# A change to a kernel

A Trainium2 kernel in Tile for eight cores. Each change is traced through the code before it is run; then its result is given, and at the end why.

## The inputs

From the reference program:

~~~python
D_MODEL = 1024
BATCH = 1
SEQ = 512
DEPTH = 1
CHUNK = 64
D_MIX = D_MODEL
D_A = D_MIX // 2
D_B = D_MIX - D_A
H_A = 8
DH_A = D_A // H_A
H_B = 8
DH_B = D_B // H_B
SGU_BLOCK = 128
Q_BLOCK = 128
D_FF = 2816
N_SUB = 3
OFF_Z_A = 0
OFF_Q = 2 * D_A
OFF_K = OFF_Q + D_B
OFF_V = OFF_K + D_B
OFF_F = OFF_V + D_B
N_IN = OFF_F + H_B
EPS = 1e-6
NEG_INF = -1e30
kernel_name = 'hybrid_sgu_fox_macaron_block'
_first_inputs = setup_float32
_narrow_inputs = setup_float32
_drawn_inputs = setup_float32
def setup_float32(seed: int = 0) -> dict:
    key = jax.random.key(0)
    ks = jax.random.split(key, 20)
    f32 = jnp.float32
    n = lambda k, shape, s: jax.random.normal(k, shape, f32) * s
    return {
        'x': n(ks[0], (BATCH, SEQ, D_MODEL), 1.0),
        'c': n(ks[1], (BATCH, D_MODEL), 1.0),
        'w_ada': n(ks[2], (DEPTH, D_MODEL, N_SUB * 3 * D_MODEL), 0.1 * D_MODEL ** -0.5),
        'b_ada': n(ks[3], (DEPTH, N_SUB * 3 * D_MODEL), 0.01),
        'norm_pre_g': 1.0 + n(ks[4], (DEPTH, N_SUB, D_MODEL), 0.02),
        'norm_post_g': 1.0 + n(ks[5], (DEPTH, N_SUB, D_MODEL), 0.02),
        'ffn_w_gate': n(ks[6], (DEPTH, 2, D_MODEL, D_FF), D_MODEL ** -0.5),
        'ffn_w_up': n(ks[7], (DEPTH, 2, D_MODEL, D_FF), D_MODEL ** -0.5),
        'ffn_w_down': n(ks[8], (DEPTH, 2, D_FF, D_MODEL), D_FF ** -0.5),
        'w_in': n(ks[9], (DEPTH, D_MODEL, N_IN), D_MODEL ** -0.5),
        'sgu_ln_g': 1.0 + n(ks[10], (DEPTH, D_A), 0.02),
        'sgu_ln_b': n(ks[11], (DEPTH, D_A), 0.02),
        'sgu_w': n(ks[12], (DEPTH, H_A, SGU_BLOCK, SGU_BLOCK), SGU_BLOCK ** -0.5),
        'sgu_b': 1.0 + n(ks[13], (DEPTH, H_A, SGU_BLOCK), 0.02),
        'fox_b_f': 2.0 + n(ks[14], (DEPTH, H_B), 0.5),
        'gnorm_a_g': 1.0 + n(ks[15], (DEPTH, D_A), 0.02),
        'gnorm_b_g': 1.0 + n(ks[16], (DEPTH, D_B), 0.02),
        'w_out': n(ks[17], (DEPTH, D_MIX, D_MODEL), D_MIX ** -0.5),
    }
def setup_float32(seed=0):
    import zlib
    import numpy as np
    out = dict(_first_inputs(seed))
    spreads = {}
    factors = {'norm_post_g': 2.973,
     'sgu_ln_g': 8.0,
     'sgu_ln_b': 8.0,
     'sgu_b': 7.465,
     'gnorm_a_g': 5.815,
     'gnorm_b_g': 5.674}
    for name, (base, spread) in spreads.items():
        noise = np.random.default_rng([zlib.crc32(name.encode()), seed]).standard_normal(out[name].shape)
        drawn = base * np.exp(spread * noise) if base else spread * noise
        out[name] = __import__('jax').numpy.asarray(drawn.astype(out[name].dtype))
    for name, factor in factors.items():
        out[name] = (out[name] * factor).astype(out[name].dtype)
    return out
def setup_float32(seed=0):
    out = dict(_narrow_inputs(seed))
    wider = {'sgu_ln_g': 6.95, 'sgu_ln_b': 6.8, 'sgu_b': 6.5, 'gnorm_a_g': 4.9, 'gnorm_b_g': 4.91}
    for name, times in wider.items():
        mean = out[name].mean()
        out[name] = (mean + times * (out[name] - mean)).astype(out[name].dtype)
    return out
def setup_float32(seed=0):
    import zlib
    import numpy as np
    out = dict(_drawn_inputs(seed))
    spreads = {}
    factors = {}
    for name, (base, spread) in spreads.items():
        noise = np.random.default_rng([zlib.crc32(name.encode()), seed]).standard_normal(out[name].shape)
        drawn = base * np.exp(spread * noise) if base else spread * noise
        out[name] = __import__('jax').numpy.asarray(drawn.astype(out[name].dtype))
    for name, factor in factors.items():
        out[name] = (out[name] * factor).astype(out[name].dtype)
    return out
def setup_inputs():
    return {k: jnp.asarray(v).astype(jnp.bfloat16) for k, v in setup_float32(0).items()}
~~~

## The kernel

This version passes the check below. Parts that the changes do not touch are left out, as marked.

~~~python
from concourse import mybir, dve_ops
import concourse.bass as bass
AF = mybir.ActivationFunctionType
OP = mybir.AluOpType
AX = mybir.AxisListType
BF = mybir.dt.bfloat16
F32 = mybir.dt.float32
ALL = ("core_a", "core_b", "hbm")
GRP = [list(range(8))]
EPS = 1e-6
NCH = 4
WB = 4
CT = 512 // NCH
OWN = CT // 8
NT = CT // 128
FW = OWN * 8
DG = 512 // CT
INFO = mybir.DependencyInfo(mybir.DependencyClass.Sync, mybir.DependencyReason.DATA)
LAT = 0.16
PRIO = 0.12
DNB = 3
PACE = 1.0
WARM = 9.0
WARM_N = 384
def input_shard_spec():
    return {
        "c": (None, ALL),
        "w_ada": (None, ALL, None),
        "ffn_w_gate": (None, None, None, ALL),
        "ffn_w_up": (None, None, None, ALL),
        "ffn_w_down": (None, None, ALL, None),
        "sgu_ln_g": (None, ALL),
        "sgu_ln_b": (None, ALL),
        "sgu_w": (None, ALL, None, None),
        "sgu_b": (None, ALL, None),
        "fox_b_f": (None, ALL),
    }
class Ev:
    def __init__(self):
        self.t = None
    def set(self, t):
        self.t = t
class Engine:
    def __init__(self, eng, order):
        self.eng, self.order = eng, order
    def __getattr__(self, name):
        fn = getattr(self.eng, name)
        def call(*a, **k):
            r = fn(*a, **k)
            self.order.last = r
            return r
        return call
class Bank:
    def __init__(self):
        self.t, self.eng, self.live = 0.0, None, 0.0
class Order:
    def __init__(self, banks):
        self.free = {"PE": 0.0, "ACT": 0.0, "DVE": 0.0, "POOL": 0.0, "DMA": 1.2}
        self.banks = {k: [Bank() for _ in range(n)] for k, n in banks.items()}
        self.tasks = []
        self.log = []
        self.last = self.idle = None
        self.cols = {}
    def spawn(self, gen, prio, t=0.0):
        task = [gen, prio, t, None]
        task[3] = next(gen, None)
        if task[3] is not None:
            self.tasks.append(task)
    def release(self, pool, bank, t):
        bank.live = t
        self.banks[pool].append(bank)
    def start_of(self, task):
        gen, prio, ready, req = task
        if isinstance(req, Ev):
            return None if req.t is None else max(ready, req.t)
        if isinstance(req, str):
            return max(ready, min(k.live for k in self.banks[req])) if self.banks[req] else None
        s = max(req[2] if len(req) > 2 and req[2] is not None else ready, self.free[req[0]])
        if len(req) > 3 and req[3] is not None and req[3].eng != req[0]:
            s = max(s, req[3].t + LAT)
        return s
# ... lines 82 to 126 left out
    def before(self, t):
        best = None
        for e, i in self.log:
            if e <= t and (best is None or e > best[0]):
                best = (e, i)
        return best and best[1]
def dc(n):
    return 0.07 + 0.00104 * n
def ac(n):
    return 0.07 + 0.0008 * n
def mm(n):
    return max(n, 64) * 0.000515
def kernel(tc, ins, outs):
    nc = tc.nc
    od = Order({"gu": 4, "dn": DNB})
    PE, ACT, DVE = Engine(nc.tensor, od), Engine(nc.scalar, od), Engine(nc.vector, od)
    POOL, SP = nc.gpsimd, nc.sync
    out = outs[0]
    spawn, release = od.spawn, od.release
    from contextlib import ExitStack
    with ExitStack() as es:
        cp = es.enter_context(tc.sbuf_pool(name="const", bufs=1))
        wp = es.enter_context(tc.sbuf_pool(name="work", bufs=WB))
        w1 = es.enter_context(tc.sbuf_pool(name="work1", bufs=1))
        ps_gu = es.enter_context(tc.psum_pool(name="psgu", bufs=4))
        ps_dn = es.enter_context(tc.psum_pool(name="psdn", bufs=DNB))
        ps_st = es.enter_context(tc.psum_pool(name="psst", bufs=1))
        es.enter_context(tc.manual_schedule())
        nc.scalar.preload_act_table_set("natural_log_exp_and_others")
        cT = cp.tile([128, 1], BF, name="cT")
        wada = cp.tile([128, 9216], BF, name="wada")
        vecn = cp.tile([128, 128], BF, name="vecn")
        vecm = cp.tile([32, 128], BF, name="vecm")
        xn = [cp.tile([128, 1024], BF, name=f"xn{t}") for t in range(4)]
        wg = [cp.tile([128, 8, 352], BF, name=f"wg{s}") for s in range(2)]
        wu = [cp.tile([128, 8, 352], BF, name=f"wu{s}") for s in range(2)]
        wd = [cp.tile([128, 3, 1024], BF, name=f"wd{s}") for s in range(2)]
        xo = cp.tile([64, 1024], BF, name="xo")
        win = cp.tile([128, 8, 321], BF, name="win")
        wsn = cp.tile([128, 128], BF, name="wsn")
        lng = cp.tile([128, 64], BF, name="lng")
        lnb = cp.tile([128, 64], BF, name="lnb")
        sgub = cp.tile([1, 128], BF, name="sgub")
        bfb = cp.tile([128, 1], BF, name="bfb")
        wout = cp.tile([128, 8, 1024], BF, name="wout")
        wsT = cp.tile([128, 128], BF, name="wsT")
        hT0 = [cp.tile([128, 8, CT], BF, name=f"hT0_{ch}") for ch in range(NCH)]
        vecT = cp.tile([128, 128], F32, name="vecT")
        gnT = cp.tile([128, 8], F32, name="gnT")
        mods = cp.tile([128, 72], F32, name="mods")
        Ssc = [cp.tile([128, 8], F32, name=f"S{s}") for s in range(3)]
        Gsc = [cp.tile([128, 8], F32, name=f"G{s}") for s in range(3)]
        scb = cp.tile([128, 1], BF, name="scb")
        NST = 128 // OWN
        stfull = ps_st.tile([128, 512], F32, name="st")
        stbank = stfull[:, 0:NST * OWN].rearrange("p (n c) -> p n c", c=OWN)
        stn = [0]
        stk = Bank()
        FT = [(0, 128), (128, 128), (256, 96)]
        FG = [(0, 1, 2)] if NT == 1 else [(0, 1), (2,)]
        pid_ = []
        def pid():
            if not pid_:
                pid_.append(SP.partition_id())
            return pid_[0]
        loaded = {}
        def gu_load(w, key, s, k0, k1):
            return lambda e: e.dma_start(out=w[s][:, k0:k1, :], in_=ins[key][0, s, k0 * 128:k1 * 128, :].rearrange("(k p) f -> p k f", p=128))
        def d_load(s, part):
            if part < 2:
                return lambda e: e.dma_start(out=wd[s][:, part, :], in_=ins["ffn_w_down"][0, s, part * 128:part * 128 + 128, :])
            return lambda e: e.dma_start(out=wd[s][0:96, 2, :], in_=ins["ffn_w_down"][0, s, 256:352, :])
        def x_load(t):
            return lambda e: e.dma_start(out=xn[t][:], in_=ins["x"][0, t * 128:(t + 1) * 128, :])
        def ada_load(a, b):
            return lambda e: e.dma_start(out=wada[:, a:b], in_=ins["w_ada"][0, :, a:b])
        def win_load(j, off, w=64):
            return lambda e: e.dma_start(out=win[:, :, j * 64:j * 64 + w], in_=ins["w_in"][0][:, bass.ds(pid() * w + off, w)].rearrange("(k p) f -> p k f", p=128))
        def wout_load(q, p0, r0):
            return lambda e: e.dma_start(out=wout[p0:p0 + 64, q:q + 2, :], in_=ins["w_out"][0, r0 + q * 64:r0 + (q + 2) * 64, :].rearrange("(r c) d -> c r d", c=64))
        def row(dst, src):
            return lambda e: e.dma_start(out=dst, in_=src)
        def xo_load(e):
            src = ins["x"][0].rearrange("(n s c) d -> n s c d", n=NCH, s=8)
            return e.dma_start(out=xo[:], in_=src[:, bass.ds(pid(), 1), :, :].rearrange("n o c d -> n (o c) d"))
        loads = [
            ("x0", x_load(0), 0.76),
            ("c", row(cT[:], ins["c"][0, :].rearrange("(p o) -> p o", o=1)), 0.06),
            ("x1", x_load(1), 0.76),
            ("ada_a", ada_load(0, 2048), 1.56),
            ("vecn0", row(vecn[0:72, :], ins["b_ada"][0, :].rearrange("(r c) -> r c", c=128)), 0.1),
            ("vecn", row(vecn[72:96, :], ins["norm_pre_g"][0].rearrange("s (r c) -> (s r) c", c=128)), 0.03),
            ("g0a", gu_load(wg, "ffn_w_gate", 0, 0, 4), 1.09),
            ("g0b", gu_load(wg, "ffn_w_gate", 0, 4, 8), 1.09),
            ("vecm0", row(vecm[0:24, :], ins["norm_post_g"][0].rearrange("s (r c) -> (s r) c", c=128)), 0.03),
            ("vecm1", row(vecm[24:32, 0:64], ins["gnorm_b_g"][0, :].rearrange("(r c) -> r c", c=64)), 0.01),
            ("vecm", row(vecm[24:32, 64:128], ins["gnorm_a_g"][0, :].rearrange("(r c) -> r c", c=64)), 0.01),
            ("u0a", gu_load(wu, "ffn_w_up", 0, 0, 4), 1.09),
            ("u0b", gu_load(wu, "ffn_w_up", 0, 4, 8), 1.09),
            ("x2", x_load(2), 0.79),
# ... lines 227 to 234 left out
            ("wq", win_load(0, 1024), 0.73), ("wu", win_load(1, 0), 0.73), ("wk", win_load(2, 1536), 0.73),
            ("bfb", row(bfb[:], ins["fox_b_f"][0:1, :].to_broadcast([128, 1])), 0.06),
            ("lng", row(lng[:], ins["sgu_ln_g"][0:1, :].to_broadcast([128, 64])), 0.09),
            ("lnb", row(lnb[:], ins["sgu_ln_b"][0:1, :].to_broadcast([128, 64])), 0.09),
            ("wsn", row(wsn[:], ins["sgu_w"][0, 0]), 0.18),
            ("sgub", row(sgub[:], ins["sgu_b"][0]), 0.01),
            ("ada_c0", ada_load(5632, 7424), 1.39),
            ("ada_c", ada_load(7424, 9216), 1.39),
        ]
        loads += [(f"wo{q}_{p0}", wout_load(q, p0, r0), 0.79) for q in range(0, 8, 2) for p0, r0 in ((64, 0), (0, 512))]
        for nm, w, key in (("g1", wg, "ffn_w_gate"), ("u1", wu, "ffn_w_up")):
            loads += [(nm + ("b" if q == 3 else str(q)), gu_load(w, key, 1, 2 * q, 2 * q + 2), 0.55) for q in range(4)]
        loads += [("d1a", d_load(1, 0), 0.8), ("d1b", d_load(1, 1), 0.8), ("d1", d_load(1, 2), 0.6)]
        for nm, _, _ in loads:
            loaded[nm] = Ev()
        def loader():
            queued, paced = 0.0, False
            for nm, fn, cost in loads:
# ... lines 253 to 258 left out
                early = nm in ("c", "vecn0", "vecn")
                ld = fn(nc.scalar if early else SP)
                if t - cost > 6.3:
                    i = od.before(t - cost - 1.3)
                    if i is not None:
                        tc.add_manual_dep(ld.ins, i.ins.name, INFO, reason="load order")
                loaded[nm].set(t + 1.25)
        def keep_warm():
            while od.free["PE"] < WARM:
                yield "PE", mm(WARM_N), 0.0
                PE.matmul(stfull[:, 128:512], ident[:], wfill[:], start=True, stop=True)
        ident = cp.tile([128, 128], BF, name="ident")
        ones = cp.tile([1, 128], BF, name="ones")
        c10 = cp.tile([128, 128], BF, name="c10")
        blk = cp.tile([128, 128], BF, name="blk")
        maskn = cp.tile([128, 128], BF, name="maskn")
        tri = cp.tile([128, 128], F32, name="tri")
        onesf = cp.tile([128, 128], F32, name="onesf")
        epsf = cp.tile([128, 1], F32, name="epsf")
        nc.vector.memset(epsf[:], EPS)
        nc.vector.memset(onesf[:], 1.0)
        wfill = cp.tile([128, 384], BF, name="wfill")
        nc.vector.memset(wfill[:], 0.0)
        POOL.memset(ident[:], 0.0)
        POOL.affine_select(ident[:], ident[:], [[-1, 128]], OP.not_equal, 1.0, base=0, channel_multiplier=1)
        POOL.memset(maskn[:], 0.0)
        POOL.affine_select(maskn[:], maskn[:], [[-1, 128]], OP.is_ge, -1e30, base=0, channel_multiplier=1)
        POOL.affine_select(tri[:], onesf[:], [[1, 128]], OP.is_ge, 0.0, base=0, channel_multiplier=-1)
        nc.vector.memset(ones[:], 1.0)
        nc.vector.memset(c10[:], 2.0 ** -10)
        nc.vector.memset(blk[:], 0.0)
        nc.vector.memset(blk[0:64, 0:64], 2.0 ** -9)
        nc.vector.memset(blk[64:128, 64:128], 2.0 ** -9)
        od.free.update({"DVE": 1.4, "ACT": 1.6, "POOL": 1.6, "PE": 1.0})
        def rsqrt(v, n, tag, scale=1.0, bank=None):
            l = wp.tile([128, n], F32, name=f"rl{tag}")
            r = wp.tile([128, n], F32, name=f"rr{tag}")
            yield "ACT", ac(n) + 0.1, None, bank
            ACT.activation(l[:], v, AF.Ln, scale=scale, bias=epsf[:, 0:1])
            yield "ACT", ac(n)
            ACT.activation(r[:], l[:], AF.Exp, scale=-0.5)
            return r
        def sigmoid(o, x, n, scale=1.0, t=None, bank=None):
            yield "ACT", ac(n), t, bank
            ACT.activation(o, x, AF.Exp, scale=-scale)
            yield "ACT", ac(n) + 0.04
            ACT.activation(o, o, AF.Ln, bias=1.0)
            yield "ACT", ac(n) + 0.04
            ACT.activation(o, o, AF.Exp, scale=-1.0)
        def transfer(wire):
            t = yield "POOL", 0.12
            od.free["POOL"] += 0.65
            s = max(od.free["DMA"], t + 0.35)
            od.free["DMA"] = s + wire
            return s + wire + 0.45
        def gather(every, mine, pattern, stream, a2a=False):
            with tc.collective(replica_groups=GRP, shared_outs=[every], sems=1, stream=stream) as cc:
                if a2a:
                    k = cc.remote_dma_broadcast_einops(every, mine, remote_sem=cc.sems[0], rearrange=pattern)
                else:
                    k = cc.remote_dma_broadcast_einops(every, mine, remote_sem=cc.sems[0], repeat=pattern)
                cc.wait_inc(cc.sems[0], k, acquire=[every])
        def bc_tok(v8):
            return v8.unsqueeze(2).to_broadcast([128, 8, OWN])
        def bc_dt(r):
            return r.unsqueeze(1).to_broadcast([128, 8, OWN])
        def colsum(sq, lhs):
            yield "PE", 8 * mm(OWN), None, stk
            st = stbank[:, stn[0] % NST, :]
            stn[0] += 1
            for dt in range(8):
                PE.matmul(st, lhs[:], sq[:, dt, :], start=dt == 0, stop=dt == 7)
            return st
        got = {k: Ev() for k in ("scb", "vecT", "vecT2", "S0", "G0", "GS", "x0", "wsT")}
        def silu_c():
            yield loaded["c"]
            th = wp.tile([128, 1], F32, name="th_c")
            yield from sigmoid(th[:], cT[:], 1, 1.0, loaded["c"].t)
            t = yield "DVE", 0.08
            DVE.tensor_mul(scb[:], th[:], cT[:])
            got["scb"].set(t + LAT)
        def vec_a():
            yield loaded["vecn"]
            bk = yield "dn"
            vps = ps_dn.tile([128, 128], BF, name="dn")
            yield "PE", 0.07
            PE.transpose(vps[:, 0:96], vecn[0:96, :], ident[0:96, 0:96])
            t = yield "DVE", 0.17
            DVE.tensor_copy(vecT[:, 0:96], vps[:, 0:96])
            release("dn", bk, t)
            got["vecT"].set(t + LAT)
        def vec_b():
            yield loaded["vecm"]
            bk = yield "dn"
            vps = ps_dn.tile([128, 32], BF, name="dn")
            yield "PE", 0.07
            PE.transpose(vps[:], vecm[:], ident[0:32, 0:32])
            yield "DVE", 0.1
            DVE.tensor_copy(vecT[:, 96:120], vps[:, 0:24])
            t = yield "DVE", 0.1
            DVE.tensor_copy(gnT[:], vps[:, 24:32])
            release("dn", bk, t)
            got["vecT2"].set(t + LAT)
        def ada(b0, b1, tag, ld, step=14):
            n = b1 - b0
            yield got["scb"]
            yield loaded[ld]
            bk = yield "dn"
            mp = ps_dn.tile([128, n], F32, name="dn")
            for c0 in range(b0, b1, step):
                yield "PE", 0.026 * min(step, b1 - c0)
                for b in range(c0, min(c0 + step, b1)):
                    PE.matmul(mp[:, b - b0:b - b0 + 1], wada[:, b * 128:(b + 1) * 128], scb[:], start=True, stop=True)
            mine = cp.tile([128, n], F32, name=f"adam{tag}")
            allm = cp.tile([128, 8, n], F32, name=f"adaa{tag}")
            t = yield "DVE", dc(n)
            DVE.tensor_copy(mine[:], mp[:])
            release("dn", bk, t)
            t = yield from transfer(0.011 * n)
            gather(allm[:], mine[:], "R p f -> S p R f", "ada" + tag)
            yield got["vecT"]
            yield "DVE", dc(8 * n), t
            DVE.tensor_reduce(mods[:, b0:b1], allm[:].rearrange("p r f -> p f r"), AX.X, OP.add)
            yield "DVE", dc(n)
            DVE.tensor_add(mods[:, b0:b1], mods[:, b0:b1], vecT[:, b0:b1])
        def mod_scale(s):
            c0 = (s * 3 + 1) * 8
            DVE.scalar_tensor_tensor(Ssc[s][:], mods[:, c0:c0 + 8], 1.0, vecT[:, 72 + 8 * s:80 + 8 * s], OP.add, OP.mult)
        def mod_gate(s):
            c0 = (s * 3 + 2) * 8
            DVE.scalar_tensor_tensor(Gsc[s][:], mods[:, c0:c0 + 8], 1.0, vecT[:, 96 + 8 * s:104 + 8 * s], OP.add, OP.mult)
        def shift(s):
            return mods[:, s * 24:s * 24 + 8]
        def ada_a():
            yield from ada(0, 16, "a", "ada_a", 16)
            t = yield "DVE", 0.08
            mod_scale(0)
            got["S0"].set(t + LAT)
        def ada_b():
            yield from ada(16, 44, "b", "ada_b")
            yield got["vecT2"]
            yield "DVE", 0.08
            mod_gate(0)
            t = yield "DVE", 0.08
            mod_scale(1)
            got["G0"].set(t + LAT)
        def ada_c():
            yield from ada(44, 72, "c", "ada_c")
            yield "DVE", 0.08
            mod_gate(1)
            yield "DVE", 0.08
            mod_scale(2)
            t = yield "DVE", 0.08
            mod_gate(2)
            got["GS"].set(t + LAT)
        h_ready = {}
        rhs_of = {}
        for ch in range(NCH):
# ... lines 417 to 420 left out
        def x_in(t):
            a = xn[t]
            ssq = wp.tile([128, 1], F32, name="ssq")
            yield loaded[f"x{t}"]
            if t % 2 == 0:
                j0 = w1.tile([128, 1024], BF, name="junk0")
                yield "ACT", 0.95
                ACT.activation(j0[:], a[:], AF.Square, accum_out=ssq[:])
            else:
                j1 = w1.tile([128, 1024], BF, name="junk1")
# ... lines 431 to 436 left out
            for half in ((0, 1, 2, 3, 4), (5, 6, 7)):
                bk = yield "gu"
                tp = ps_gu.tile([128, len(half), 128], BF, name="gu")
# ... lines 440 to 463 left out
        def x_own():
            yield loaded["xo"]
            bk = yield "dn"
            xop = ps_dn.tile([128, 8, 64], BF, name="dn")
            yield "PE", 0.4
            for dt in range(8):
                PE.transpose(xop[:, dt, :], xo[:, dt * 128:(dt + 1) * 128], ident[0:64, 0:64])
            x0 = cp.tile([128, NCH, 8, OWN], F32, name="x0")
            t = yield "DVE", dc(512)
            DVE.tensor_copy(x0[:], xop[:].rearrange("p t (n c) -> p n t c", c=OWN))
            release("dn", bk, t)
            for ch in range(NCH):
                xcur[(0, ch)] = x0[:, ch]
            got["x0"].set(t + LAT)
        def ws_prep():
            yield loaded["wsn"]
            bk = yield "dn"
            wps = ps_dn.tile([128, 128], BF, name="dn")
            yield "PE", 0.07
            PE.transpose(wps[:], wsn[:], ident[:])
            yield "DVE", 0.2
            DVE.tensor_copy(wsT[:], wps[:])
            t = yield "DVE", 0.08
            DVE.memset(wsT[64:128, 0:64], 0.0)
            release("dn", bk, t)
            got["wsT"].set(t + LAT)
        recvs = {(w, ch): Ev() for w in range(2) for ch in range(NCH)}
        recv_t = {}
        def ffn(s, ch, prio):
            w = s // 2
            actT = wp.tile([128, 3, CT], BF, name="actT")
            for e in h_ready[(s, ch)]:
# ... lines 496 to 498 left out
            def act(i0, n_ft, ft, g, u, kg, ku, t0, ev_u, left, ev):
                n = n_ft * CT
                fm = FT[ft][1]
                th = wp.tile([128, n_ft, CT], F32, name=f"th{fm}")
                gt = wp.tile([128, n_ft, CT], F32, name=f"gt{fm}")
                yield from sigmoid(th[0:fm], g[0:fm, i0:i0 + n_ft], n, 1.0, t0, kg)
                tg = yield "DVE", dc(n), None, kg
                DVE.tensor_mul(gt[0:fm], th[0:fm], g[0:fm, i0:i0 + n_ft])
                yield ev_u
                t = yield "DVE", dc(n), None, ku
                DVE.tensor_mul(actT[0:fm, ft:ft + n_ft, :], gt[0:fm], u[0:fm, i0:i0 + n_ft])
                left[0] -= 1
                if not left[0]:
                    release("gu", kg, tg)
                    release("gu", ku, t)
                ev.set(t + LAT)
            for grp in FG:
                kg = yield "gu"
                ku = yield "gu"
                g = ps_gu.tile([128, len(grp), CT], F32, name="gu")
                u = ps_gu.tile([128, len(grp), CT], F32, name="gu")
# ... lines 520 to 527 left out
                for j in range(2):
                    yield loaded["gu"[j] + f"{w}b"]
                    for i, ft in enumerate(grp):
                        f0, fm = FT[ft]
                        t = yield "PE", 8 * mm(CT), 0.0, (kg, ku)[j]
                        for k in range(8):
                            PE.matmul((g, u)[j][0:fm, i, :], (wg, wu)[j][w][:, k, f0:f0 + fm], rhs(k), start=k == 0, stop=k == 7)
                    if j == 0:
                        for i0, n_ft, ft in subs:
                            ev = Ev()
                            done.append(ev)
                            spawn(act(i0, n_ft, ft, g, u, kg, ku, t + LAT, ev_u, left, ev), prio - 1, t + LAT)
                    else:
                        ev_u.set(t + LAT)
            part = wp.tile([128, 8, 8, OWN], BF, name="part")
            recv = wp.tile([128, 8, FW], BF, name="recv")
            for e in done:
                yield e
            yield loaded[f"d{w}"]
            outs_ = []
            def evac(g, dn, bk, t0, ev):
                o = part[:, :, g * DG:(g + 1) * DG, :].rearrange("p s t c -> p t s c")
                i = dn[:].rearrange("p t (s c) -> p t s c", c=OWN)
                if od.free["ACT"] <= od.free["DVE"]:
                    t = yield "ACT", ac(512), t0, bk
                    ACT.activation(o, i, AF.Copy)
                else:
                    t = yield "DVE", dc(512), t0, bk
                    DVE.tensor_copy(o, i)
                release("dn", bk, t)
                ev.set(t + LAT)
            for g in range(8 // DG):
                bk = yield "dn"
                dn = ps_dn.tile([128, DG, CT], F32, name="dn")
                for j in range(DG):
                    dt = g * DG + j
                    t = yield "PE", 3 * mm(CT), 0.0, bk
                    for ft, (f0, fm) in enumerate(FT):
                        PE.matmul(dn[:, j, :], wd[w][0:fm, ft, dt * 128:(dt + 1) * 128], actT[0:fm, ft, :], start=ft == 0, stop=ft == 2)
                ev = Ev()
                outs_.append(ev)
                spawn(evac(g, dn, bk, t + LAT, ev), 0, t + LAT)
            for e in outs_:
                yield e
            t = yield from transfer(0.0057 * CT)
            gather(recv[:], part[:].rearrange("p s t c -> p s (t c)"), "R p S f -> S p R f", ch, a2a=True)
            recv_t[(w, ch)] = recv
            recvs[(w, ch)].set(t)
        ys = {ch: Ev() for ch in range(NCH)}
        def exchange(s, ch):
            if s == 1:
                yield ys[ch]
                yield got["GS"]
                t0 = ys[ch].t
                y, bk = ys[ch].y
            else:
                yield recvs[(s // 2, ch)]
                if s == 0:
                    yield got["x0"]
                    yield got["G0"]
                bk = yield "dn"
                y = ps_dn.tile([128, 8, OWN], F32, name="dn")
                t0 = yield "PE", 8 * mm(CT), None, bk
                for r in range(8):
                    PE.matmul(y[:].rearrange("p t c -> p (t c)"), ident[:], recv_t[(s // 2, ch)][:, r, :], start=r == 0, stop=r == 7)
                t0 += LAT
            x = xcur[(s, ch)]
            half = 1.0 if s == 1 else 0.5
            sq = wp.tile([128, 8, OWN], BF, name="sq")
            yG = wp.tile([128, 8, OWN], F32, name="yG")
            ts = yield "ACT", ac(CT), t0, bk
            ACT.activation(sq[:], y[:], AF.Square)
            def scaled():
                te = yield "DVE", dc(CT), ts, bk
                DVE.scalar_tensor_tensor(yG[:], y[:], half, bc_tok(Gsc[s][:]), OP.mult, OP.mult)
                release("dn", bk, te)
                yG_done.set(te)
            yG_done = Ev()
            spawn(scaled(), 0)
            st = yield from colsum(sq, c10)
            r = yield from rsqrt(st, OWN, "n", 1.0, stk)
            yield yG_done
            t = wp.tile([128, 8, OWN], F32, name="yt")
            yield "DVE", dc(CT)
            DVE.tensor_mul(t[:], yG[:], bc_dt(r[:]))
            if s == 2:
                xb = wp.tile([128, 8, OWN], BF, name="xb")
                yield "DVE", dc(CT)
                DVE.tensor_add(xb[:], t[:], x)
                ob = wp.tile([OWN, 1024], BF, name="ob")
                tb_ = od.free["DVE"] + LAT
                ends = []
                for hf in range(2):
                    bk = yield "dn"
                    op_ = ps_dn.tile([OWN, 512], BF, name="dn")
                    t1 = yield "PE", 0.27, tb_, bk
                    for dt in range(4):
                        PE.transpose(op_[:, dt * 128:(dt + 1) * 128], xb[:, hf * 4 + dt, :], ident[:])
                    def out_half(hf, op_, bk, t1, ev):
                        o = ob[:, hf * 512:(hf + 1) * 512]
                        if hf == 0:
                            te = yield "ACT", ac(512), t1, bk
                            ACT.activation(o, op_[:], AF.Copy)
                        else:
                            te = yield "DVE", dc(512), t1, bk
                            DVE.tensor_copy(o, op_[:])
                        release("dn", bk, te)
                        ev.set(te + LAT)
# ... lines 636 to 645 left out
            xnew = cp.tile([128, 8, OWN], F32, name=f"xnew{s}_{ch}")
# ... lines 647 to 649 left out
            sq2 = wp.tile([128, 8, OWN], BF, name="sq")
            xS = wp.tile([128, 8, OWN], F32, name="xS")
# ... lines 652 to 657 left out
            t = wp.tile([128, 8, OWN], F32, name="yt")
            yield "DVE", dc(CT)
            DVE.tensor_mul(t[:], xS[:], bc_dt(r[:]))
            h = wp.tile([128, 8, OWN], BF, name="h")
            yield "DVE", dc(CT)
            DVE.tensor_add(h[:], t[:], bc_tok(shift(s + 1)))
            hg = cp.tile([128, 8, FW], BF, name=f"hg{ch}") if s == 0 else hT0[ch]
# ... lines 665 to 673 left out
        kT = cp.tile([64, 512], BF, name="kT")
        vat = cp.tile([128, 4, 64], BF, name="vat")
        ncb = cp.tile([128, 512], F32, name="ncb")
        lf = cp.tile([128, 4], F32, name="lf")
# ... lines 678 to 680 left out
        def gelu(x, n, p0, p1, shape, tag, t0, bank):
            sq = wp.tile(shape, F32, name=f"gs{tag}")
            z = wp.tile(shape, F32, name=f"gz{tag}")
            g = wp.tile(shape, F32, name=f"gg{tag}")
            yield "ACT", ac(n), t0, bank
            ACT.activation(sq[p0:p1], x, AF.Square, scale=0.044715 ** 0.5)
            t = yield "DVE", dc(n), None, bank
            DVE.scalar_tensor_tensor(z[p0:p1], sq[p0:p1], 1.0, x, OP.add, OP.mult)
            yield from sigmoid(z[p0:p1], z[p0:p1], n, 2 * 0.7978845608028654, t + LAT)
            t = yield "DVE", dc(n), None, bank
            DVE.tensor_mul(g[p0:p1], z[p0:p1], x)
            return g, t
        def mixer(ch, prio):
            tb, T0 = ch * CT, ch * NT
            Y = wp.tile([128, CT], BF, name="Y")
            u_done, joined = Ev(), []
            shares = {}
            def share(pool, bk, t):
                if id(bk) in shares:
                    release(pool, bk, max(t, shares[id(bk)]))
                else:
                    shares[id(bk)] = t
            def forget(nat, kn, t0):
                fx = wp.tile([128, NT], F32, name="fx")
                ax = wp.tile([128, NT], F32, name="ax")
# ... lines 706 to 723 left out
                cb = ps_dn.tile([128, NT, 128], F32, name="dn")
# ... lines 725 to 734 left out
                ncb_ready[ch].set(te + LAT)
            def sgu_u(qu, kq, t0):
                g, te = yield from gelu(qu[64:128, :], CT, 64, 128, [128, CT], "u", t0, kq)
                share("gu", kq, te)
                u_done.g = g
                u_done.set(te + LAT)
            def sgu_v(nat, kn, t0, ev):
# ... lines 742 to 744 left out
                vst = wp.tile([128, 2, NT], F32, name="vst")
                va_ = w1.tile([128, 64], F32, name="vjunka")
                vb_ = w1.tile([128, 64], F32, name="vjunkb")
# ... lines 748 to 752 left out
                vall = wp.tile([128, 8, 2 * NT], F32, name="vall")
                te = yield from transfer(0.05)
                gather(vall[:], vst[:].rearrange("p a b -> p (a b)"), "R p f -> S p R f", 8 + ch)
                sv = wp.tile([128, 2, NT], F32, name="sv")
                m2 = wp.tile([128, NT], F32, name="m2")
                va = wp.tile([128, NT], F32, name="va")
                vl = wp.tile([128, NT, 64], F32, name="vl")
                vb = wp.tile([128, NT, 64], BF, name="vb")
# ... lines 761 to 778 left out
                gate = ps_dn.tile([128, NT, 128], F32, name="dn")
# ... lines 780 to 787 left out
            def attend(t, qT, ev):
                T = T0 + t
# ... lines 790 to 793 left out
                S = ps_dn.tile([128, 512], F32, name="dn")
# ... lines 795 to 797 left out
                Sx = wp.tile([128, 512], F32, name="Sx")
                mx = wp.tile([128, 1], F32, name="mx")
                rs = wp.tile([128, 1], F32, name="rs")
# ... lines 801 to 803 left out
                P = wp.tile([128, 512], BF, name="P")
# ... lines 805 to 811 left out
                pt = ps_gu.tile([128, 4, 128], BF, name="gu")
                yield "PE", 0.11 * (T + 1), None, bk
                for b in range(T + 1):
                    PE.transpose(pt[:, b, :], P[:, b * 128:(b + 1) * 128], ident[:])
                PT = wp.tile([128, 4, 128], BF, name="PT")
                te = yield "ACT", ac(n), None, bk
                ACT.activation(PT[:, 0:T + 1, :], pt[:, 0:T + 1, :], AF.Copy)
                release("gu", bk, te)
                for c in range(ch + 1):
                    yield v_ready[c]
                bk = yield "dn"
                yb = ps_dn.tile([64, 128], F32, name="dn")
# ... lines 824 to 827 left out
                DVE.tensor_copy(Y[0:64, t * 128:(t + 1) * 128], yb[:])
                release("dn", bk, te)
                ev.set(te + LAT)
            def join():
                for e in joined:
                    yield e
                Yr = wp.tile([128, 8, OWN], BF, name="Yr")
                te = yield from transfer(0.0007 * CT)
                gather(Yr[:], Y[:].rearrange("p (s c) -> p s c", c=OWN), "R p S c -> S p R c", ch, a2a=True)
                sq = wp.tile([128, 8, OWN], BF, name="sq")
                yg = wp.tile([128, 8, OWN], F32, name="yG")
                yield "ACT", ac(CT), te
                ACT.activation(sq[:], Yr[:], AF.Square)
                yield got["vecT2"]
                yield "DVE", dc(CT), te
                DVE.tensor_mul(yg[:], Yr[:], bc_tok(gnT[:]))
                st = yield from colsum(sq, blk)
                r = yield from rsqrt(st, OWN, "n", 1.0, stk)
                yn = wp.tile([128, 8, OWN], BF, name="yn")
                te = yield "DVE", dc(CT)
                DVE.tensor_mul(yn[:], yg[:], bc_dt(r[:]))
                yield loaded["wo6_0"]
                bk = yield "dn"
                y = ps_dn.tile([128, 8, OWN], F32, name="dn")
                for dt in range(8):
                    te = yield "PE", 8 * mm(OWN), (te + LAT if dt == 0 else 0.0), bk
                    for R in range(8):
                        PE.matmul(y[:, dt, :], wout[:, R, dt * 128:(dt + 1) * 128], yn[:, R, :], start=R == 0, stop=R == 7)
                ys[ch].y = y, bk
                ys[ch].set(te + LAT)
            yield h_ready[(1, ch)][0]
            hg = rhs_of[(1, ch)]
            yield loaded["wva"]
            kn = yield "dn"
            nat = ps_dn.tile([128, NT, 129], F32, name="dn")
            for t in range(NT):
                te = yield "PE", 8 * mm(129), 0.0, kn
                for k in range(8):
                    PE.matmul(nat[:, t, :], hg[:, k, t * 128:(t + 1) * 128], win[:, k, 192:321], start=k == 0, stop=k == 7)
            ev = Ev()
            joined.append(ev)
            spawn(forget(nat, kn, te + LAT), prio, te + LAT)
            spawn(sgu_v(nat, kn, te + LAT, ev), prio, te + LAT)
            yield loaded["wk"]
            kq = yield "gu"
            qu = ps_gu.tile([128, CT], F32, name="gu")
            tq = yield "PE", 8 * mm(CT), 0.0, kq
            for k in range(8):
                PE.matmul(qu[:], win[:, k, 0:128], hg[:, k, :], start=k == 0, stop=k == 7)
            spawn(sgu_u(qu, kq, tq + LAT), prio, tq + LAT)
            kk = yield "gu"
            kp = ps_gu.tile([64, CT], F32, name="gu")
# ... lines 880 to 882 left out
            qT = wp.tile([64, CT], BF, name="qT")
# ... lines 884 to 908 left out
        for ch in range(NCH):
# ... lines 910 to 917 left out
        od.idle = od.tasks[-1]
        od.run()
~~~

## The check

Each version is built for the chip and then run in the instruction-level simulator with its race detector on. The run must end, and the outputs must be finite and agree with the reference within bounds. A version can fail by a data race, a semaphore race, a deadlock, NaN or inf, wrong values, a read of memory that it has not written, or a refusal by the build. The simulator fills memory that was never written with NaN and refuses most reads of bytes that still belong to an earlier tile. Tile gives a tile its slot at its first write; tiles of one tag take their slots in the order in which the code first writes them, while other ready work may be reordered; a deadlock over slots is found when the kernel is built. The race detector takes semaphore waits and drains, with what follows from them, as order. Queue order serves between TensorE's matmuls and transposes, except in the row-tile case below; on another engine it does not order a compute instruction's write after an earlier compute instruction's read, whatever the distance. It also counts as data races, when nothing orders them, two engines on one PSUM bank and 32-partition quadrant, reads included; two matmuls from different row tiles of one tiling mode into one bank and quadrant; and two Pool instructions in which different Q7 cores both read or both write the same 16 partitions, the cores being counted from each operand's start partition. A wait on an engine's compute instruction covers its earlier compute instructions. Most reads of SBUF or PSUM bytes last written under another tensor's name are refused, padding included.

## Change 1, to the kernel above

~~~diff
--- before.py
+++ after.py
@@ -34,6 +34,8 @@
         "sgu_w": (None, ALL, None, None),
         "sgu_b": (None, ALL, None),
         "fox_b_f": (None, ALL),
+        "gnorm_a_g": (None, ALL),
+        "gnorm_b_g": (None, ALL),
     }
 class Ev:
     def __init__(self):
@@ -168,11 +170,11 @@
         lnb = cp.tile([128, 64], BF, name="lnb")
         sgub = cp.tile([1, 128], BF, name="sgub")
         bfb = cp.tile([128, 1], BF, name="bfb")
-        wout = cp.tile([128, 8, 1024], BF, name="wout")
+        wout = cp.tile([128, 1024], BF, name="wout")
         wsT = cp.tile([128, 128], BF, name="wsT")
         hT0 = [cp.tile([128, 8, CT], BF, name=f"hT0_{ch}") for ch in range(NCH)]
         vecT = cp.tile([128, 128], F32, name="vecT")
-        gnT = cp.tile([128, 8], F32, name="gnT")
+        gnT = cp.tile([128, 1], F32, name="gnT")
         mods = cp.tile([128, 72], F32, name="mods")
         Ssc = [cp.tile([128, 8], F32, name=f"S{s}") for s in range(3)]
         Gsc = [cp.tile([128, 8], F32, name=f"G{s}") for s in range(3)]
@@ -202,8 +204,8 @@
             return lambda e: e.dma_start(out=wada[:, a:b], in_=ins["w_ada"][0, :, a:b])
         def win_load(j, off, w=64):
             return lambda e: e.dma_start(out=win[:, :, j * 64:j * 64 + w], in_=ins["w_in"][0][:, bass.ds(pid() * w + off, w)].rearrange("(k p) f -> p k f", p=128))
-        def wout_load(q, p0, r0):
-            return lambda e: e.dma_start(out=wout[p0:p0 + 64, q:q + 2, :], in_=ins["w_out"][0, r0 + q * 64:r0 + (q + 2) * 64, :].rearrange("(r c) d -> c r d", c=64))
+        def wout_load(p0, r0):
+            return lambda e: e.dma_start(out=wout[p0:p0 + 64, :], in_=ins["w_out"][0][bass.ds(pid() * 64 + r0, 64), :])
         def row(dst, src):
             return lambda e: e.dma_start(out=dst, in_=src)
         def xo_load(e):
@@ -219,8 +221,8 @@
             ("g0a", gu_load(wg, "ffn_w_gate", 0, 0, 4), 1.09),
             ("g0b", gu_load(wg, "ffn_w_gate", 0, 4, 8), 1.09),
             ("vecm0", row(vecm[0:24, :], ins["norm_post_g"][0].rearrange("s (r c) -> (s r) c", c=128)), 0.03),
-            ("vecm1", row(vecm[24:32, 0:64], ins["gnorm_b_g"][0, :].rearrange("(r c) -> r c", c=64)), 0.01),
-            ("vecm", row(vecm[24:32, 64:128], ins["gnorm_a_g"][0, :].rearrange("(r c) -> r c", c=64)), 0.01),
+            ("vecm1", row(vecm[24:25, 0:64], ins["gnorm_b_g"][0:1, :]), 0.01),
+            ("vecm", row(vecm[24:25, 64:128], ins["gnorm_a_g"][0:1, :]), 0.01),
             ("u0a", gu_load(wu, "ffn_w_up", 0, 0, 4), 1.09),
             ("u0b", gu_load(wu, "ffn_w_up", 0, 4, 8), 1.09),
             ("x2", x_load(2), 0.79),
@@ -241,7 +243,7 @@
             ("ada_c0", ada_load(5632, 7424), 1.39),
             ("ada_c", ada_load(7424, 9216), 1.39),
         ]
-        loads += [(f"wo{q}_{p0}", wout_load(q, p0, r0), 0.79) for q in range(0, 8, 2) for p0, r0 in ((64, 0), (0, 512))]
+        loads += [("woa", wout_load(64, 0), 0.4), ("wo", wout_load(0, 512), 0.4)]
         for nm, w, key in (("g1", wg, "ffn_w_gate"), ("u1", wu, "ffn_w_up")):
             loads += [(nm + ("b" if q == 3 else str(q)), gu_load(w, key, 1, 2 * q, 2 * q + 2), 0.55) for q in range(4)]
         loads += [("d1a", d_load(1, 0), 0.8), ("d1b", d_load(1, 1), 0.8), ("d1", d_load(1, 2), 0.6)]
@@ -284,6 +286,8 @@
         POOL.memset(maskn[:], 0.0)
         POOL.affine_select(maskn[:], maskn[:], [[-1, 128]], OP.is_ge, -1e30, base=0, channel_multiplier=1)
         POOL.affine_select(tri[:], onesf[:], [[1, 128]], OP.is_ge, 0.0, base=0, channel_multiplier=-1)
+        identf = cp.tile([128, 128], F32, name="identf")
+        POOL.affine_select(identf[:], onesf[:], [[-1, 128]], OP.is_equal, 0.0, base=0, channel_multiplier=1)
         nc.vector.memset(ones[:], 1.0)
         nc.vector.memset(c10[:], 2.0 ** -10)
         nc.vector.memset(blk[:], 0.0)
@@ -352,11 +356,11 @@
             bk = yield "dn"
             vps = ps_dn.tile([128, 32], BF, name="dn")
             yield "PE", 0.07
-            PE.transpose(vps[:], vecm[:], ident[0:32, 0:32])
+            PE.transpose(vps[:, 0:25], vecm[0:25, :], ident[0:25, 0:25])
             yield "DVE", 0.1
             DVE.tensor_copy(vecT[:, 96:120], vps[:, 0:24])
             t = yield "DVE", 0.1
-            DVE.tensor_copy(gnT[:], vps[:, 24:32])
+            DVE.tensor_copy(gnT[:], vps[:, 24:25])
             release("dn", bk, t)
             got["vecT2"].set(t + LAT)
         def ada(b0, b1, tag, ld, step=14):
@@ -487,8 +491,19 @@
             DVE.memset(wsT[64:128, 0:64], 0.0)
             release("dn", bk, t)
             got["wsT"].set(t + LAT)
-        recvs = {(w, ch): Ev() for w in range(2) for ch in range(NCH)}
+        recvs = {(w, ch): Ev() for w in range(3) for ch in range(NCH)}
         recv_t = {}
+        def evac(part, g, dn, bk, t0, ev):
+            o = part[:, :, g * DG:(g + 1) * DG, :].rearrange("p s t c -> p t s c")
+            i = dn[:].rearrange("p t (s c) -> p t s c", c=OWN)
+            if od.free["ACT"] <= od.free["DVE"]:
+                t = yield "ACT", ac(512), t0, bk
+                ACT.activation(o, i, AF.Copy)
+            else:
+                t = yield "DVE", dc(512), t0, bk
+                DVE.tensor_copy(o, i)
+            release("dn", bk, t)
+            ev.set(t + LAT)
         def ffn(s, ch, prio):
             w = s // 2
             actT = wp.tile([128, 3, CT], BF, name="actT")
@@ -545,17 +560,6 @@
                 yield e
             yield loaded[f"d{w}"]
             outs_ = []
-            def evac(g, dn, bk, t0, ev):
-                o = part[:, :, g * DG:(g + 1) * DG, :].rearrange("p s t c -> p t s c")
-                i = dn[:].rearrange("p t (s c) -> p t s c", c=OWN)
-                if od.free["ACT"] <= od.free["DVE"]:
-                    t = yield "ACT", ac(512), t0, bk
-                    ACT.activation(o, i, AF.Copy)
-                else:
-                    t = yield "DVE", dc(512), t0, bk
-                    DVE.tensor_copy(o, i)
-                release("dn", bk, t)
-                ev.set(t + LAT)
             for g in range(8 // DG):
                 bk = yield "dn"
                 dn = ps_dn.tile([128, DG, CT], F32, name="dn")
@@ -566,31 +570,27 @@
                         PE.matmul(dn[:, j, :], wd[w][0:fm, ft, dt * 128:(dt + 1) * 128], actT[0:fm, ft, :], start=ft == 0, stop=ft == 2)
                 ev = Ev()
                 outs_.append(ev)
-                spawn(evac(g, dn, bk, t + LAT, ev), 0, t + LAT)
+                spawn(evac(part, g, dn, bk, t + LAT, ev), 0, t + LAT)
             for e in outs_:
                 yield e
             t = yield from transfer(0.0057 * CT)
             gather(recv[:], part[:].rearrange("p s t c -> p s (t c)"), "R p S f -> S p R f", ch, a2a=True)
             recv_t[(w, ch)] = recv
             recvs[(w, ch)].set(t)
-        ys = {ch: Ev() for ch in range(NCH)}
         def exchange(s, ch):
-            if s == 1:
-                yield ys[ch]
+            w = (0, 2, 1)[s]
+            yield recvs[(w, ch)]
+            if s == 0:
+                yield got["x0"]
+                yield got["G0"]
+            elif s == 1:
                 yield got["GS"]
-                t0 = ys[ch].t
-                y, bk = ys[ch].y
-            else:
-                yield recvs[(s // 2, ch)]
-                if s == 0:
-                    yield got["x0"]
-                    yield got["G0"]
-                bk = yield "dn"
-                y = ps_dn.tile([128, 8, OWN], F32, name="dn")
-                t0 = yield "PE", 8 * mm(CT), None, bk
-                for r in range(8):
-                    PE.matmul(y[:].rearrange("p t c -> p (t c)"), ident[:], recv_t[(s // 2, ch)][:, r, :], start=r == 0, stop=r == 7)
-                t0 += LAT
+            bk = yield "dn"
+            y = ps_dn.tile([128, 8, OWN], F32, name="dn")
+            t0 = yield "PE", 8 * mm(CT), None, bk
+            for r in range(8):
+                PE.matmul(y[:].rearrange("p t c -> p (t c)"), ident[:], recv_t[(w, ch)][:, r, :], start=r == 0, stop=r == 7)
+            t0 += LAT
             x = xcur[(s, ch)]
             half = 1.0 if s == 1 else 0.5
             sq = wp.tile([128, 8, OWN], BF, name="sq")
@@ -831,30 +831,51 @@
             def join():
                 for e in joined:
                     yield e
-                Yr = wp.tile([128, 8, OWN], BF, name="Yr")
-                te = yield from transfer(0.0007 * CT)
-                gather(Yr[:], Y[:].rearrange("p (s c) -> p s c", c=OWN), "R p S c -> S p R c", ch, a2a=True)
-                sq = wp.tile([128, 8, OWN], BF, name="sq")
-                yg = wp.tile([128, 8, OWN], F32, name="yG")
-                yield "ACT", ac(CT), te
-                ACT.activation(sq[:], Yr[:], AF.Square)
+                sq = wp.tile([128, CT], BF, name="sqY")
+                yield "ACT", ac(CT)
+                ACT.activation(sq[:], Y[:], AF.Square)
+                yield "PE", 0.1, None, stk
+                st = stbank[:, stn[0] % NST, 0:2]
+                stn[0] += 1
+                PE.matmul(st, sq[:], blk[:, 63:65], start=True, stop=True)
+                s1 = wp.tile([128, 2], F32, name="s1")
+                yall = wp.tile([128, 8, 2], F32, name="yall")
+                s2 = wp.tile([128, 2], F32, name="s2")
+                te = yield "DVE", 0.08, None, stk
+                DVE.tensor_copy(s1[:], st)
+                te = yield from transfer(0.05)
+                gather(yall[:], s1[:], "R p f -> S p R f", ch)
+                yield "DVE", 0.1, te
+                DVE.tensor_reduce(s2[:], yall[:].rearrange("p r f -> p f r"), AX.X, OP.add)
+                yield "PE", 0.55, None, stk
+                R = stfull[:, 128 * (1 + ch % 3):128 * (2 + ch % 3)]
+                for q in range(2):
+                    PE.matmul(R[64 * q:64 * q + 64], s2[:, q:q + 1].to_broadcast([128, 64]), identf[:], start=True, stop=True)
+                r = yield from rsqrt(R, CT, "m", 1.0, stk)
                 yield got["vecT2"]
-                yield "DVE", dc(CT), te
-                DVE.tensor_mul(yg[:], Yr[:], bc_tok(gnT[:]))
-                st = yield from colsum(sq, blk)
-                r = yield from rsqrt(st, OWN, "n", 1.0, stk)
-                yn = wp.tile([128, 8, OWN], BF, name="yn")
+                yn = wp.tile([128, CT], BF, name="yn")
                 te = yield "DVE", dc(CT)
-                DVE.tensor_mul(yn[:], yg[:], bc_dt(r[:]))
-                yield loaded["wo6_0"]
-                bk = yield "dn"
-                y = ps_dn.tile([128, 8, OWN], F32, name="dn")
-                for dt in range(8):
-                    te = yield "PE", 8 * mm(OWN), (te + LAT if dt == 0 else 0.0), bk
-                    for R in range(8):
-                        PE.matmul(y[:, dt, :], wout[:, R, dt * 128:(dt + 1) * 128], yn[:, R, :], start=R == 0, stop=R == 7)
-                ys[ch].y = y, bk
-                ys[ch].set(te + LAT)
+                DVE.scalar_tensor_tensor(yn[:], Y[:], gnT[:, 0:1], r[:], OP.mult, OP.mult)
+                yield loaded["wo"]
+                part = wp.tile([128, 8, 8, OWN], BF, name="part")
+                recv = wp.tile([128, 8, FW], BF, name="recv")
+                outs_ = []
+                for g in range(8 // DG):
+                    bk = yield "dn"
+                    dn = ps_dn.tile([128, DG, CT], F32, name="dn")
+                    t = yield "PE", DG * mm(CT), te + LAT, bk
+                    for j in range(DG):
+                        dt = g * DG + j
+                        PE.matmul(dn[:, j, :], wout[:, dt * 128:(dt + 1) * 128], yn[:], start=True, stop=True)
+                    ev = Ev()
+                    outs_.append(ev)
+                    spawn(evac(part, g, dn, bk, t + LAT, ev), 0, t + LAT)
+                for e in outs_:
+                    yield e
+                t = yield from transfer(0.0057 * CT)
+                gather(recv[:], part[:].rearrange("p s t c -> p s (t c)"), "R p S f -> S p R f", ch, a2a=True)
+                recv_t[(2, ch)] = recv
+                recvs[(2, ch)].set(t)
             yield h_ready[(1, ch)][0]
             hg = rhs_of[(1, ch)]
             yield loaded["wva"]
~~~

### Trace

**Step 1. The diff in order.**
- Spec: `gnorm_a_g` and `gnorm_b_g` become sharded, 64 values a core.
- `wout` goes from `[128, 8, 1024]` to `[128, 1024]`, and `gnT` from `[128, 8]` to `[128, 1]`.
- `wout_load(p0, r0)` takes 64 rows at `pid() * 64 + r0`; the loads are `woa` and `wo`.
- `vecm1` and `vecm` fill only row 24 of `vecm`.
- New `identf`, fp32 `[128, 128]`, made on Pool from `onesf`.
- `vec_b` transposes 25 rows; `gnT` takes column 24.
- `recvs` gets a third w; `evac` moves out of `ffn` and takes `part`.
- `exchange` treats s = 1 like the others, with w = 2; `ys` goes.
- `join`: the Yr exchange goes. A gather of statistics, a broadcast matmul into the `st` bank, a partial product and an a2a replace it. New tags: `sqY`, `s1`, `yall`, `s2`, `rlm`, `rrm`. `part` and `recv` are shared with `ffn`.

**Step 2. Do the gains land on the right partitions?** Row 24 of `vecm` holds `gnorm_b_g` in columns 0:64 and `gnorm_a_g` in 64:128. After the transpose, `vps[:, 24]` has b on partitions 0..63 and a on 64..127. `Y[0:64, ...]` is written from attention's `yb`, and `sgu_u` works on partitions 64:128. The old code read rows `(r c)` with r the source core, and the shard of core r is that row. The halves match.

**Step 3. The transpose of 25 rows.** `PE.transpose(vps[:, 0:25], vecm[0:25, :], ident[0:25, 0:25])` gives 25 bf16 elements per partition. The Trainium skill's PSUM page says that a 2-byte transpose writes in pairs, and that an odd count zeroes the half-word after the last element. Does that hit anything? Elements 0..23 form twelve words; element 24 lies at byte 48, the low half of its word, so slot 25 receives zero. `vps` is 32 wide, so slot 25 is inside the tile, and the copies read only `0:24` and `24:25`. Rows 0..23 come from `vecm0`, row 24 from the two new loads, so all 25 rows are written. Rows 25..31 are no longer read. Nothing unwritten enters; a builder rule on odd counts cannot be read off here.

**Step 4. `wout`.** Partitions 64:128 take w_out rows `pid*64 + 0`, the a half; partitions 0:64 take `pid*64 + 512`, the b half. For pid 7 the last rows are 448..511 and 960..1023, in range. `w_out` is not in the shard spec, so the full matrix is present. The loads go through `SP`, where `pid()` lives; neither name is in the early set. `loaded["wo"]` has its Ev from the loop over `loads`. Part of `loader` is left out, so whether it names the old keys cannot be seen.

**Step 5. The sums of squares.** `PE.matmul(st, sq[:], blk[:, 63:65])`: K = 128 channels, M = 128 tokens, N = 2. Column 63 of `blk` is 2^-9 on rows 0..63 and 0 below; column 64 is 0 above and 2^-9 on rows 64..127. So `st[token, 0]` is the core's b sum over 512 and `st[token, 1]` its a sum. `blk` is wholly written by its three memsets. Column 63 starts at byte 126, a multiple of two, legal for bf16. `st` is two columns of a 16-column slot in `stbank`; NST = 8, so the index is at most 7.

**Step 6. The gather of sums.** `s1` is `[128, 2]` and `yall` `[128, 8, 2]`, with pattern "R p f -> S p R f". Each core puts its pair at index R. The reduce over "p f r" gives `s2[token, q]`, the full mean of 512 squares. That is what the old `colsum(sq, blk)` formed over 8 R and 64 partitions.

**Step 7. Broadcast back.** `identf`: the pattern gives p − j; where it is 0 the one of `onesf` stays, elsewhere 0.0 is filled. For q = 0, lhsT is `s2[:, 0:1]` repeated 64 times and rhs `identf`, so out[m, n] = s2[n, 0] on partitions 0..63; q = 1 writes partitions 64..127. Both operands are fp32. The contraction spans all 128 rows in both, so the row tile is the same and only the column tile differs. Bank columns for ch 0, 1, 2, 3 are 128, 256, 384, 128; the end is at most 512.

**Step 8. Does `start=True` in the `st` bank damage another group?** The skill's PSUM page says that it clears written bits over the bank and quadrants, not the data. `colsum` issues its eight matmuls after one yield, with none in between, so no group is open when these singles issue. Earlier results in other slots keep their data. `keep_warm` also writes columns 128:512, but stops at `WARM`. ACT's Ln on `R`, DVE's copy of `st` and PE's writes all go through the one tile `stfull`, and accesses of two engines to one bank of a tensor are serialized. A PSUM conflict closes there.

**Step 9. Normalising and the product.** `yn = (Y * gnT[:, 0:1]) * r`, where `r` is `[128, 128]`, partition half by token. Matmul: `wout[:, dt*128:...]` by `yn` gives 128 model dims by 128 tokens from this core's 128 channels. With DG = 4, `dn` is 4 × 128 fp32 = 2 KiB, one bank. g = 0 covers dt 0..3, g = 1 dt 4..7. Each j is a single start/stop matmul into its own columns.

**Step 10. Partial sums to owners.** `evac` writes `part[:, s, t, c]`; the two calls fill t 0:4 and 4:8, all of `part`. `join` waits for `outs_` before the gather. `recv[:, r, :]` is 128 wide in (t c) order. `exchange` sums eight of them through `ident` into `y` as `p (t c)`. For s = 1, `(0, 2, 1)[1]` = 2, matching `recv_t[(2, ch)]`; s = 2 gives 1, matching w = 1 of `ffn(2)`. `half` stays 1.0.

**Step 11. Can the shared `part` and `recv` tags lock?** Four slots now serve twelve tiles. Each chunk's chain is ffn0, exchange 0, mixer, exchange 1, ffn2, exchange 2, and each exchange reads the chunk's `recv` before the next is written. So at most one `recv` per chunk is live, four in all. For m0 after f0..f3, f0 was read before `h_ready[(1, 0)]`. `part` frees after its send. The old `y` bank held across `ys` is gone.

**Step 12. Stream `ch` twice in a row.** The `yall` gather and the following a2a use stream `ch`. Could a fast core's second send be counted toward a slow core's first wait? A core sends `part` only after all eight `s1` arrive. Each gather opens its own `tc.collective(... sems=1 ...)` and waits `cc.wait_inc(cc.sems[0], k, ...)`. How a stream separates successive collectives is not shown, and the stream of the hg gather is in left-out lines of `exchange`. This stays a possibility, not a finding.

**Step 13. Leftovers.** `evac` is defined ahead of both users, and its new argument is passed at both calls. SBUF: `wout` drops 14 KiB; the new tags add far less. No printed line uses `ys`, `Yr` or `wo6_0` any more.

**Step 14. Weighing.** Layout, sums and slot counts all close on printed lines. The riskiest new access is the write of `recv` by peers on stream `ch` directly after `yall`; `cc.wait_inc(..., acquire=[every])` on its own collective covers the local read. The odd transpose closes by slot 25 lying inside `vps`. A pass is expected, with a semaphore race on the reused stream as the main reserve.

Verdict before the run: it passes the check (chance of passing: 70 in 100).

### Result

The version passed the check.

## Why change 1 passed

A near version was refused by the build:

~~~text
AssertionError: matmul: the stationary operand (lhsT) lowers to [[2, 128], [1, 2], [0, 64]], which must be a [K, M] pattern with exactly one free dimension (got 3 dims including the partition dim); slice or rearrange lhsT so its free dims merge (the compiler back end: "RHS AP can only have one free dimension")
~~~

From that version to this one:

~~~diff
--- before.py
+++ after.py
@@ -848,7 +848,8 @@
                 yield "DVE", 0.1, te
                 DVE.tensor_reduce(s2[:], yall[:].rearrange("p r f -> p f r"), AX.X, OP.add)
-                yield "PE", 0.35, None, stk
+                yield "PE", 0.55, None, stk
                 R = stfull[:, 128 * (1 + ch % 3):128 * (2 + ch % 3)]
-                PE.matmul(R, s2[:].unsqueeze(2).to_broadcast([128, 2, 64]), identf[:], start=True, stop=True)
+                for q in range(2):
+                    PE.matmul(R[64 * q:64 * q + 64], s2[:, q:q + 1].to_broadcast([128, 64]), identf[:], start=True, stop=True)
                 r = yield from rsqrt(R, CT, "m", 1.0, stk)
                 yield got["vecT2"]
~~~

The riskiest new place is the step that turns per-token sums into a per-partition factor. `s2` holds two means per token, and `r` must carry the first on partitions 0 to 63 and the second on 64 to 127.

The near version did this in one matmul with `s2[:].unsqueeze(2).to_broadcast([128, 2, 64])` as stationary operand. Its free pattern is [1, 2], [0, 64]: a step of one and a step of zero, which cannot merge. The build's message states the rule: lhsT must be a [K, M] pattern with exactly one free dimension.

In this version `s2[:, q:q + 1].to_broadcast([128, 64])` leaves one free dimension, step 0 and count 64, and the loop over q writes `R[64 * q:64 * q + 64]`. Both matmuls contract all 128 rows, and each product has the single nonzero term of `identf`. Their outputs start at partitions 0 and 64, so they lie in different quadrants.

The reuse of stream `ch` by the two gathers of `join` also held in the run. Each opens its own `tc.collective` and announces its count on `cc.sems[0]`, and this core's later reads of `yall` and `recv` wait for that count through `acquire=[every]`. How the stream keeps the two collectives apart is not shown.

On a chip. No chip run of this version is shown, and a pass in the simulator leaves that open.

The trace in hindsight. The forecast was right. Steps 2, 6, 9 and 10 close the layout, and step 7 finds the values and the column tiles right, but it does not test the stationary operand's free dimensions, which is where the near version was refused.

Step 11 is not contradicted by the printed lines: `part` and `recv` are tiles of separate names, each with WB = 4 slots and twelve first writes, and each `exchange` reads its chunk's `recv` before the chunk's next one. The lines that set `h_ready` and the spawning order are left out, so that order is partly inferred.

The pass settles step 12's doubt about the stream in the simulator, and it shows that the build takes step 3's odd transpose and that nothing in `loader` breaks for want of step 4's old keys.

To carry over. When a matmul's stationary operand is a broadcast view, write out its free dimensions as step and count, and check that they merge into one; then check that split outputs start on the partitions meant.
